# A change to a kernel

A Trainium2 kernel in raw Bass. Each change is traced through the code before it is run; then its result is given, and at the end why.

## The inputs

From the reference program:

~~~python
D_MODEL = 1024
BATCH = 1
SEQ = 256
DEPTH = 2
HEAD_DIM = 64
N_HEAD_SLOTS = D_MODEL // HEAD_DIM
MIX_WIDTH = N_HEAD_SLOTS * HEAD_DIM
HEADS_PER_MIXER = N_HEAD_SLOTS // 2
KV_HEADS = 2
GROUP = HEADS_PER_MIXER // KV_HEADS
HQ = HEADS_PER_MIXER * HEAD_DIM
KVW = KV_HEADS * HEAD_DIM
Q_BLOCK = 128
NSA_CMP_LEN = 32
NSA_CMP_STRIDE = 16
NSA_SEL_LEN = 64
NSA_SEL_TOP = 8
NSA_WINDOW = 512
NSA_FORCE = 1e4
SWA_WINDOW = 128
MOBA_BLOCK = 256
MOBA_TOP = 3
MOBA_Q_CHUNK = 32
REL_BUCKETS = 32
REL_MAX_DIST = 128
D_FF = ((8 * D_MODEL // 3 + 255) // 256) * 256
RMS_EPS = 1e-6
NEG = -1e30
AB_WIDTH = HQ + 6 * KVW + 3 * HEADS_PER_MIXER + HQ + 2 * KVW
CD_WIDTH = HQ + 2 * KVW + 3 * HQ
N_EVEN = (DEPTH + 1) // 2
N_ODD = DEPTH // 2
DEPTH_2 = 1
MIX_WIDTH_2 = D_MODEL
ATTN_WIDTH = MIX_WIDTH_2 // 2
N_Q_HEADS = ATTN_WIDTH // HEAD_DIM
N_KV_HEADS = 2
KV_WIDTH = N_KV_HEADS * HEAD_DIM
TOK_WIDTH = MIX_WIDTH_2 - ATTN_WIDTH
N_TOK_HEADS = TOK_WIDTH // HEAD_DIM
CHUNK = 128
def setup_inputs(seed=0):
    out = dict(first_inputs(seed))
    for name, value in second_inputs(seed + 1).items():
        if name != "x":
            out[name + "_2"] = value
    return out
def setup_inputs(seed=0):
    import zlib
    import numpy as np
    out = dict(_drawn_inputs(seed))
    spreads = {}
    factors = {'swa_sinks': 8.0,
     'b_ada_2': 5.744,
     'g_norm1_2': 5.083,
     'g_q_2': 8.0,
     'g_k_2': 8.0,
     'g_tok_v_2': 8.0,
     'b_s_2': 8.0,
     'g_attn_out_2': 7.397,
     'g_tok_out_2': 7.247,
     'g_norm2_2': 5.274,
     'b_conv_2': 8.0}
    for name, (base, spread) in spreads.items():
        noise = np.random.default_rng([zlib.crc32(name.encode()), seed]).standard_normal(out[name].shape)
        drawn = base * np.exp(spread * noise) if base else spread * noise
        out[name] = __import__('jax').numpy.asarray(drawn.astype(out[name].dtype))
    for name, factor in factors.items():
        out[name] = (out[name] * factor).astype(out[name].dtype)
    return out
~~~

## The kernel

This version passes the check below. Parts that the changes do not touch are left out, as marked.

~~~python
import math
from contextlib import ExitStack
import numpy as np
import concourse.bass as bass
from concourse import mybir
F32 = mybir.dt.float32
F32R = mybir.dt.float32r
ALU = mybir.AluOpType
ACT = mybir.ActivationFunctionType
AX = mybir.AxisListType.X
P = 128
D = 1024
KT = D // P
S = 256
QT = S // P
HD = 64
H = 8
G = 2
FF = 2816
FT = FF // P
REL = 32
NCMP, CLEN, CSTR = 15, 32, 16
EPS = 1e-6
BIG = 1e30
UW = 1024
COPIES = 16
RING = 6
MW = 3 * D
MC = MW // 2
AB_UNITS, CD_UNITS, SB_UNITS = 24, 27, 24
FFN_UNITS = 3 * FT
BASE = {}
# ... lines 33 to 37 left out
N_UNITS = _p
CONST = {}
# ... lines 40 to 45 left out
CONST_COLS = _c
EARLY = {}
# ... lines 48 to 51 left out
EARLY_COLS = _c
PARAM = {}
# ... lines 54 to 59 left out
PARAM_COLS = _c
def rel_bucket(dist):
    n = np.maximum(dist, 0)
    nf = np.maximum(n, 1).astype(np.float32)
    large = 16 + (np.log(nf / np.float32(16)) / np.float32(math.log(8.0)) * np.float32(16)).astype(np.int32)
    return np.where(n < 16, n, np.minimum(large, 31))
# ... lines 66 to 68 left out
    def put(name, a, to=c, where=CONST):
        at, n = where[name]
        a = np.asarray(a, np.float32).reshape(a.shape[0], -1)
        assert a.shape[1] == n, name
        to[:a.shape[0], at:at + n] = a
# ... lines 74 to 120 left out
class Count:
    def __init__(self, sem):
        self.sem, self.n, self.i, self.per = sem, 0, None, 0
    def inc(self, ins):
        ins.then_inc(self.sem, 1)
        self.n += 1
        return ins
    def now(self):
        return self.n if self.i is None else self.i * self.per + self.n
    def enter(self, i, per):
        self.i, self.per, self.first = i, per, self.n
    def leave(self, turns):
        assert self.n - self.first == self.per, (self.n - self.first, self.per)
        self.n = self.first + turns * self.per
        self.i = None
def build_program(nc, A):
    with ExitStack() as ctx:
        def sb(name, shape, dt=F32):
            return ctx.enter_context(nc.sbuf_tensor(name, shape, dt))
        def sem(name):
            return ctx.enter_context(nc.semaphore(name))
# ... lines 142 to 159 left out
        tt = otok[:, :, :].rearrange("p q (k s) -> p (q k) s", s=S)
        sn = sb("sn", [P, 2, 512])
        pr = sb("pr", [P, 2, 512])
        pt = sb("pt", [P, 2, 512])
        sq = sb("sq", [P, 2, 512])
        lnms = sb("lnms", [P, S])
        rstd = sb("rstd", [P, S])
# ... lines 167 to 189 left out
        bank = [ctx.enter_context(nc.psum_tensor(f"bank{i}", [P, 512], F32)) for i in range(8)]
        def const(name, rows=P):
            at, n = CONST[name]
            return con[0:rows, at:at + n]
        def param(name, rows=P):
            at, n = PARAM[name]
            return par[0:rows, at:at + n]
        def early_const(name, rows=P):
            at, n = EARLY[name]
            return early[0:rows, at:at + n]
        ident, ones = const("ident"), const("ones")
# ... lines 201 to 228 left out
        sq_ready = sem("sq_ready")
        sq_used = sem("sq_used")
        pair_ready = sem("pair_ready")
# ... lines 232 to 296 left out
        NORMS = ["A0", "B0", "A1", "B1", "A2", "B2", "A3", "B3", "A4", "A5", "A6"]
        MISC = ["table", "bc", "mod0a", "cmpk", "kcT", "cmpv", "vrep", "mod0g", "cscore", "gates", "gatesT", "cpt0",
# ... lines 299 to 302 left out
        NPROJ = {"ab": 16, "cd": 18, "sb": 14}
        VALUES = {"ab": (range(13, 16), 0), "cd": (range(13, 18), 3), "sb": (range(5, 10), 8)}
        ATT = {"ab": [(0, 5, 2, 0, 0), (8, 5, 3, 1, 0), (16, 9, 4, 2, 8)], "cd": [(24, 0, 4, 0, 0)],
               "sb": [(32, 0, 4, 0, None)]}
        gates_f = sq[0:24, 0, S:2 * S]
        MIX_ORDER = (2, 3, 0, 1)
        def mix_src(b):
            if b < 2:
                return sn[:, b, :]
            return proj[:, 5 + 2 * (b - 2):7 + 2 * (b - 2), :].rearrange("p a s -> p (a s)")
        def slot_of(a):
            return 0 if 24 <= a < 32 else a % 2
        def slot_freed(a):
            return a if 24 <= a < 32 else a - 1
        def proj_bank(phase, e):
            last = NPROJ[phase] - e
            return bank[4 + e % 2] if last > 2 else bank[4 - last]
# ... lines 320 to 325 left out
        def mod_jobs(m):
            return [(m, k, n * MC, MC) for k in range(KT) for n in range(2)]
        JOBS = ([(0, k, n * D, D) for n in range(2) for k in range(KT)] + [(0, k, 2 * D, D) for k in range(KT)]
                + mod_jobs(1) + mod_jobs(2) + mod_jobs(3) + mod_jobs(4) + mod_jobs(5))
        JOBS_AT_START = 2 * KT
        JOBS_END = [JOBS_AT_START + KT + 2 * KT * m for m in range(6)]
        assert JOBS_END[-1] == len(JOBS)
        SHARED_JOBS = range(4, 11)
        def jobs_done(phase, e):
            if phase == "ab":
                return JOBS_AT_START + min(KT, e + 1) + min(SHARED_JOBS[0], max(0, e - 9))
            at = JOBS_END[2 if phase == "cd" else 4]
            n = NPROJ[phase]
            if phase == "cd":
                return at + min(10, (e * 5 + 5) // 8)
            return at + min(n // 2, (e + 1) // 2) if e < 100 else at + min(16, n // 2 + (e - 99))
        start_slots = ([acc0[:, 2 * D:3 * D], sn[:, :, :].rearrange("p a b -> p (a b)"),
                        pr[:, :, :].rearrange("p a b -> p (a b)")]
                       + [modbuf[:, :, :].rearrange("p a b -> p (a b)")[:, n * D:(n + 1) * D] for n in range(3)]
                       + [otok[:, q, :] for q in range(QT)]
                       + [vt[:, :, :, :].rearrange("p q a b -> p (q a b)")[:, 0:D]])
        SLOTS = len(start_slots)
        def job_value(q):
            return 16 * ((q - JOBS_AT_START) // 2 + 1)
        def job_buffer(q):
            width = JOBS[q][3]
            if q < JOBS_AT_START:
                return start_slots[q % SLOTS], start_full[q % SLOTS], 16 * (q // SLOTS + 1)
            return modbuf[:, q % 2, 0:width], mod_full[q % 2], job_value(q)
        mod_src = [A["mod_w"][m] for m in range(4)] + [A["w_ada"][:, 0:MW], A["w_ada"][:, MW:2 * MW]]
        def cls(p):
            return p % 3, p // 3 + 1
        def wait_unit(eng, p):
            c, n = cls(p)
            eng.wait_ge(unit_used[c], n)
        Y_UNIT = {"ab": BASE["ab"] + 16, "cd": BASE["cd"] + 18, "sb": BASE["sb"] + 14}
        FIDX = {"f0": 0, "f1": 1, "f2": 2}
        def wait_y(eng, phase, b):
            if phase in Y_UNIT:
                wait_unit(eng, Y_UNIT[phase] + 2 * b + 1)
            elif b < 3:
                eng.wait_ge(y_ready, 3 * FIDX[phase] + b + 1)
            else:
                wait_unit(eng, BASE[phase] + 3 * FT - 1)
        def bcast(ap, shape):
            return ap.broadcast_to(shape)
        def add_pairs(eng, tensor_tensor, norm):
            n = NORMS.index(norm)
            for b in range(4):
                eng.wait_ge(sq_ready, 4 * n + b + 1)
                tensor_tensor(sq[:, b % 2, 0:S], sq[:, b % 2, 0:S], sq[:, b % 2, S:2 * S],
                              ALU.add).then_inc(pair_ready, 1)
        def do_job(eng, ops, q):
            m, k, col, width = JOBS[q]
            src, landed, value = job_buffer(q)
            eng.wait_ge(landed, value)
            dst = acc0[:, col:col + width]
            cc = cvec[:, 0, :] if m < 4 else csil[:, :]
            if q >= 1:
                eng.wait_ge(mod_used, q)
            if k == 0:
                ops.tensor_scalar(dst, src, cc[:, 0:1], None, ALU.mult).then_inc(mod_used, 1)
            else:
                ops.scalar_tensor_tensor(out=dst, in0=src, scalar=cc[:, k:k + 1], in1=dst,
                                         op0=ALU.mult, op1=ALU.add).then_inc(mod_used, 1)
        block = ctx.enter_context(nc.Block())
        @block.sync
        def _(sp):
            def load_unit(p, b=None, i=None):
                if p >= N_UNITS and i is None:
                    return
                c, n = cls(p)
                slot = p % RING
                if i is None:
                    if p >= RING:
                        sp.wait_ge(lo_ready[c], n - 2)
                    src = A["weights"][p]
                else:
                    sp.wait_ge(lo_ready[c], i * 2 + (n - 2))
                    src = A["weights"][bass.ds(i * RING + p, 1)].rearrange("o p n -> (o p) n")
                sp.dma_start(raw[:, slot, :], src).then_inc(raw_full[slot], 16)
            def load_job(q):
                m, k, col, width = JOBS[q]
                depth = SLOTS if q < JOBS_AT_START else 2
                if q >= depth:
                    sp.wait_ge(mod_used, q - depth + 1)
                dst, landed, _ = job_buffer(q)
                sp.dma_start(dst, mod_src[m][k * P:(k + 1) * P, col:col + width]).then_inc(landed, 16)
# ... lines 414 to 452 left out
            def ffn(base, m):
                def step(t, i=None, jobs=False):
# ... lines 455 to 460 left out
                    if jobs:
# ... lines 462 to 464 left out
                        src = mod_src[m][bass.ds(i * P, P), n * MC:(n + 1) * MC]
                        sp.dma_start(modbuf[:, q % 2, :], src).then_inc(mod_full[q % 2], 16)
                step(0)
                step(1)
# ... lines 469 to 473 left out
            def jobs_between(phase, e, done):
                up = (jobs_done(phase, e) if e < NPROJ[phase] else done if e < NPROJ[phase] + 2 else
                      JOBS_END[5] if phase == "sb" else min(done + 2, JOBS_END[3]))
                for q in range(done, up):
                    load_job(q)
                return up
# ... lines 480 to 492 left out
            for b in range(4):
                sp.wait_ge(out_ready, b + 1)
                sp.dma_start(A["out"][:, 2 * b:2 * b + 2, :], tt[:, 2 * b:2 * b + 2, :]).then_inc(out_stored, 16)
            sp.wait_ge(out_stored, 64)
        @block.gpsimd
        def _(pool):
            def split_low(b, par_=None, i=None):
                slot = 3 * (b % 2) + 2
                n = b + 1
                pool.wait_ge(hi_ready[2], n if i is None else i * 2 + n)
                nc.gpsimd.tensor_tensor(wL[:, slot, :], raw[:, slot, :], wH[:, slot, :].bitcast(F32),
                                        ALU.subtract).then_inc(lo_ready[2], 1)
            nc.gpsimd.memset(strips[:, :, :], 0.0).then_inc(cw_zero, 1)
            nc.gpsimd.memset(epst[:, :], EPS).then_inc(eps_ready, 1)
            def plain(first, last):
                for b in range(first, last):
                    split_low(b)
            def looped(b0):
                with pool.Fori(0, 8) as i:
                    split_low(b0, i=i)
                    split_low(b0 + 1, i=i)
            def zero_acc1():
                nc.gpsimd.memset(acc1, 0.0).then_inc(acc_zero, 1)
            def pairs(norm):
                add_pairs(pool, nc.gpsimd.tensor_tensor, norm)
            f0, cd, f1, sb0, f2 = (BASE[f] // 3 for f in ("f0", "cd", "f1", "sb", "f2"))
            pairs("A0")
            plain(0, 6)
            for n in SHARED_JOBS:
                q = JOBS_END[0] + n
                _, _, col, width = JOBS[q]
                pool.wait_ge(job_scaled, 2 * (n - SHARED_JOBS[0] + 1))
                pool.wait_ge(mod_used, q)
                acc = acc0[:, col:col + width]
                nc.gpsimd.tensor_tensor(acc, acc, modbuf[:, q % 2, :], ALU.add).then_inc(mod_used, 1)
            plain(6, f0 + 1)
            pairs("A1")
            wait_y(pool, "ab", 3)
            zero_acc1()
            plain(f0 + 1, f0 + 3)
# ... lines 533 to 536 left out
            pairs("A3")
            wait_y(pool, "cd", 3)
            zero_acc1()
            plain(f1 + 1, f1 + 3)
# ... lines 541 to 550 left out
        def _(act):
            chain = Count(act_done)
            def link(ins):
                chain.inc(ins)
                act.wait_ge(chain.sem, chain.now())
            class Cursor:
                at = 0
            hi = Cursor()
            def split_high(p, i=None):
                c, n = cls(p)
                slot = p % RING
                if i is None:
                    act.wait_ge(raw_full[slot], 16 * (p // RING + 1))
                    if p >= RING:
                        act.wait_ge(unit_used[c], n - 2)
                else:
                    act.wait_ge(raw_full[slot], i * 16 + 16 * (p // RING + 1))
                    act.wait_ge(unit_used[c], i * 2 + (n - 2))
                nc.scalar.activation(wH[:, slot, :], raw[:, slot, :], ACT.Copy).then_inc(hi_ready[c], 1)
            def split_upto(n):
                while hi.at < min(n, N_UNITS):
                    split_high(hi.at)
                    hi.at += 1
            def norm_rstd(n):
                act.wait_ge(sq_used, 4 * n + 4)
                link(nc.scalar.activation(lnms[:, :], bank[6][:, 0:S], ACT.Ln, bias=epst[:, 0:1], scale=1.0 / D))
                nc.scalar.activation(rstd[:, :], lnms[:, :], ACT.Exp, scale=-0.5).then_inc(rstd_ready, 1)
            def squares(n, ready, src):
                for b in range(4):
                    ready(b)
                    if 4 * n + b >= 2:
                        act.wait_ge(sq_used, 4 * n + b - 1)
                    nc.scalar.activation(sq[:, b % 2, :], src(b), ACT.Square).then_inc(sq_ready, 1)
            def norm_a(a, split_first=False):
                n = NORMS.index(f"A{a}")
                squares(n, lambda b: act.wait_ge(x_landed, 16) if a == 0 else act.wait_ge(x_ready, 4 * a - 4 + b + 1),
                        lambda b: xfl[:, b * 512:(b + 1) * 512])
                norm_rstd(n)
                if split_first:
                    split_upto(2)
                if a < 6:
                    for b in range(4):
                        act.wait_ge(hf_ready, 4 * a + b + 1)
                        if b == 0:
                            act.wait_ge(misc_taken, misc[f"mod{a}a"] + 1)
                        for k in range(2 * b, 2 * b + 2):
                            last = nc.scalar.activation(hH[:, k, :], tt[:, k, :], ACT.Identity,
                                                        bias=mv[:, a, k:k + 1])
                        last.then_inc(hH_ready, 1)
            def norm_b(i, phase):
                n = NORMS.index(f"B{i}")
                squares(n, lambda b: wait_y(act, phase, b), lambda b: bank[b][:, :])
                norm_rstd(n)
            def take_proj(phase, e, dst, scale=1.0, func=ACT.Copy):
                wait_unit(act, BASE[phase] + e)
                nc.scalar.activation(dst, proj_bank(phase, e)[:, 0:S], func, scale=scale).then_inc(proj_done, 1)
            def take_value(phase, e, func=ACT.Copy):
                tiles, first = VALUES[phase]
                n = first + e - tiles[0]
                if e - tiles[0] >= 2:
                    act.wait_ge(v_turned, n - 1)
                take_proj(phase, e, sq[:, n % 2, 0:S], func=func)
            def exp_rows(a, buf, src_banks=None):
                act.wait_ge(neg_ready, a + 1)
                if src_banks is None:
                    cuts = ((0, P), (P, 3 * P))
                else:
                    cuts = ((0, S), (S, 2 * S))
                for q, (lo, up) in enumerate(cuts):
                    src = sn[:, buf, lo:up] if src_banks is None else src_banks[:, lo:up]
                    last = nc.scalar.activation(pr[:, buf, lo:up], src, ACT.Exp, bias=nm[:, a, q:q + 1],
                                                scale=-1.0, accum_out=sm[:, a, q:q + 1])
                last.then_inc(prob_ready, 1)
            def oT_high(o0, n=4):
                for b in range(n):
                    act.wait_ge(oT_psum, o0 + b + 1)
                    nc.scalar.activation(hHf[:, b * 512:(b + 1) * 512], bank[4 + b % 2][:, :],
                                         ACT.Copy).then_inc(oTH_ready, 1)
            def ffn(phase, norm):
                base = BASE[phase]
                g0 = TILE0[phase]
                def step(t, i=None):
                    def at(n, per):
                        return n if i is None else i * per + n
# ... lines 635 to 643 left out
                    else:
# ... lines 645 to 650 left out
                        act.wait_ge(conv_ready, at(t + 1, 2))
                        nc.scalar.activation(sn[:, t % 2, 0:S], pr[:, t % 2, 0:S], ACT.Silu).then_inc(silu_ready, 1)
                    act.wait_ge(af_ready, at(g0 + t + 1, 2))
                    if t >= 2:
# ... lines 655 to 677 left out
            for e in range(16):
                split_upto(min(e + 5, 27))
                if e == 12:
                    act.wait_ge(cmp_sub, 1)
                    nc.scalar.activation(pr[:, 0, 0:S], sn[:, 0, 0:S], ACT.Exp, scale=-1.0).then_inc(cmp_exp, 1)
                if e == 15:
                    act.wait_ge(misc_psum, misc["cpt1"] + 1)
# ... lines 685 to 695 left out
            def scale_half(n, half):
                q = JOBS_END[0] + n
                _, k, col, width = JOBS[q]
                src, landed, value = job_buffer(q)
                cols = slice(half * width // 2, (half + 1) * width // 2)
                act.wait_ge(landed, value)
                nc.scalar.activation(src[:, cols], src[:, cols], ACT.Copy,
                                     scale=cvec[:, 0, k:k + 1]).then_inc(job_scaled, 1)
# ... lines 704 to 731 left out
            for h in range(H + 1):
# ... lines 733 to 735 left out
                if h < H:
                    act.wait_ge(zabs_ready, h + 1)
                    link(nc.scalar.activation(stick_sp[h % 2], stick_sp[h % 2], ACT.Exp, scale=-1.0))
                    nc.scalar.activation(stick_sp[h % 2], stick_sp[h % 2], ACT.Ln,
                                         bias=ones[:, 0:1]).then_inc(zlog_ready, 1)
                if h >= 1:
                    act.wait_ge(fw_ready, h)
# ... lines 743 to 753 left out
            for e in range(14):
                split_upto(min(base + e + 5, end + 3))
                if e < 5:
                    take_proj("sb", e, proj[:, e, :])
                    act.wait_ge(proj_done, PROJ0["sb"] + e + 1)
                    nc.scalar.activation(tt[:, e, :], proj[:, e, :], ACT.Square).then_inc(qk_sq, 1)
                elif e == 5:
                    take_value("sb", e)
                    act.wait_ge(qk_ms, 5)
                    for n, src in enumerate((bank[2][:, :], bank[3][:, :], bank[6][:, 0:S])):
                        dst = qk_rs[n]
                        link(nc.scalar.activation(dst, src, ACT.Ln, bias=epst[:, 0:1], scale=1.0 / HD))
                        nc.scalar.activation(dst, dst, ACT.Exp, scale=-0.5).then_inc(qk_rstd, 1)
                elif e < 10:
                    take_value("sb", e, func=ACT.Gelu_apprx_tanh)
                else:
                    if e == 13:
                        nc.scalar.preload_act_table_set("natural_log_exp_and_others")
                        act.wait_ge(tokv_ms, 1)
                        link(nc.scalar.activation(small[:, 16:32], small[:, 0:16], ACT.Ln, bias=epst[:, 0:1],
                                                  scale=1.0 / HD))
                        nc.scalar.activation(small[:, 32:48], small[:, 16:32], ACT.Exp, scale=-0.5
                                             ).then_inc(tokv_rstd, 1)
                        exp_rows(32, 0, bank[4])
                        exp_rows(33, 1, bank[5])
                    take_proj("sb", e, proj[:, e - 5, :], func=ACT.Gelu_apprx_tanh)
            nc.scalar.preload_act_table_set("natural_log_exp_and_others")
            for a in range(34, 40):
                if a >= 34:
                    act.wait_ge(pt_psum, a - 1)
                exp_rows(a, a % 2, bank[4 + a % 2])
            act.wait_ge(tokms, 1)
            link(nc.scalar.activation(lnms[:, :], bank[2][:, 0:S], ACT.Ln, bias=epst[:, 0:1], scale=1.0 / 512))
            nc.scalar.activation(rstd[:, :], lnms[:, :], ACT.Exp, scale=-0.5).then_inc(tokrstd, 1)
            def mix_high(n):
                b = MIX_ORDER[n]
                act.wait_ge(mixf_ready, n + 1)
                nc.scalar.activation(hHf[:, b * 512:(b + 1) * 512], mix_src(b), ACT.Copy).then_inc(mixH_ready, 1)
            mix_high(0)
            mix_high(1)
            act.wait_ge(otok_ready, 3)
            for q in range(QT):
                link(nc.scalar.activation(sn[:, q, :], otok[:, q, 0:512], ACT.Square,
                                          accum_out=small[:, 48 + q:49 + q]))
            link(nc.scalar.activation(small[:, 50:52], small[:, 48:50], ACT.Ln, bias=epst[:, 0:1], scale=1.0 / 512))
# ... lines 799 to 807 left out
        def _(dve):
            chain = Count(dve_done)
            def link(ins):
                chain.inc(ins)
                dve.wait_ge(chain.sem, chain.now())
            class Cursor:
                at = 0
                job = 0
            lo = Cursor()
            V = nc.vector
            def split_low(p, i=None):
                c, n = cls(p)
                slot = p % RING
                dve.wait_ge(hi_ready[c], n if i is None else i * 2 + n)
                V.tensor_tensor(wL[:, slot, :], raw[:, slot, :], wH[:, slot, :].bitcast(F32),
                                ALU.subtract).then_inc(lo_ready[c], 1)
            def split_upto(n):
                while lo.at < min(n, N_UNITS):
                    if lo.at % 3 != 2:
                        split_low(lo.at)
                    lo.at += 1
            def jobs_upto(n):
                while lo.job < n:
                    do_job(dve, V, lo.job)
                    lo.job += 1
            def take(name):
                dve.wait_ge(misc_psum, misc[name] + 1)
            def taken(ins):
                ins.then_inc(misc_taken, 1)
            def mod_vector(m, name, lo_=0, up=24):
                take(name)
                taken(V.tensor_tensor(mv[:, m, lo_:up], bank[7][:, lo_:up], modb[:, m, lo_:up], ALU.add))
                dve.wait_ge(misc_taken, misc[name] + 1)
                if lo_ == 0:
                    w = normw[:, 2 * m if m < 4 else 8 + (m - 4), :]
                    link(V.scalar_tensor_tensor(out=sc1[:, m, :], in0=mv[:, m, KT:2 * KT], scalar=1.0, in1=w,
                                                op0=ALU.add, op1=ALU.mult))
                if up == 24:
                    if m < 4:
                        link(V.tensor_tensor(gw1[:, m, :], mv[:, m, 2 * KT:24], normw[:, 2 * m + 1, :], ALU.mult))
                    else:
                        link(V.tensor_copy(gw1[:, m, :], mv[:, m, 2 * KT:24]))
            def norm_a(a):
                n = NORMS.index(f"A{a}")
                scale = sc1[:, a, :] if a < 6 else normw[:, 10, :]
                if 1 <= a < 6:
                    mod_vector(a, f"mod{a}a", 0, 16)
                dve.wait_ge(rstd_ready, n + 1)
                def lower(b):
                    dve.wait_ge(hH_ready, 4 * a + b + 1)
                    for k in range(2 * b, 2 * b + 2):
                        last = V.scalar_tensor_tensor(out=hL[:, k, :], in0=tt[:, k, :], scalar=mv[:, a, k:k + 1],
                                                      in1=hH[:, k, :].bitcast(F32), op0=ALU.add, op1=ALU.subtract)
                    last.then_inc(h_ready, 1)
                for b in range(4):
                    for k in range(2 * b, 2 * b + 2):
                        last = V.scalar_tensor_tensor(out=tt[:, k, :], in0=x[:, k, :], scalar=scale[:, k:k + 1],
                                                      in1=rstd[:, :], op0=ALU.mult, op1=ALU.mult)
                    last.then_inc(hf_ready if a < 6 else out_ready, 1)
                    if a < 6 and b >= 1:
                        lower(b - 1)
                if a < 6:
                    lower(3)
                if 1 <= a < 6:
                    mod_vector(a, f"mod{a}g", 16, 24)
            def norm_b(i, m):
                add_pairs(dve, V.tensor_tensor, f"B{i}")
                dve.wait_ge(rstd_ready, NORMS.index(f"B{i}") + 1)
                for b in range(4):
                    link(V.tensor_tensor(tt[:, 2 * b:2 * b + 2, :],
                                         bank[b][:, :].rearrange("p (k s) -> p k s", k=2),
                                         bcast(rstd[:, :].unsqueeze(1), [P, 2, S]), ALU.mult))
                    for k in range(2 * b, 2 * b + 2):
                        last = V.scalar_tensor_tensor(out=x[:, k, :], in0=tt[:, k, :], scalar=gw1[:, m, k:k + 1],
                                                      in1=x[:, k, :], op0=ALU.mult, op1=ALU.add)
                    last.then_inc(x_ready, 1)
            def residual(phase, m):
                for b in range(4):
                    wait_y(dve, phase, b)
                    for k in range(2 * b, 2 * b + 2):
                        last = V.scalar_tensor_tensor(out=x[:, k, :], in0=bank[b][:, (k % 2) * S:(k % 2 + 1) * S],
                                                      scalar=gw1[:, m, k:k + 1], in1=x[:, k, :],
                                                      op0=ALU.mult, op1=ALU.add)
                    last.then_inc(x_ready, 1)
            def values(phase, e):
                tiles, first = VALUES[phase]
                if e - 1 in tiles:
                    col = e - 1 - tiles[0]
                    n = first + col
                    dve.wait_ge(v_turned, n + 1)
                    V.tensor_copy(vt[:, :, col, :], bank[n % 2][:, 0:S].rearrange("p (q n) -> p q n", q=QT)
                                  ).then_inc(v_ready, 1)
            def neg_scores(a, strip, first=3e38):
                dve.wait_ge(scores_psum, a + 1)
                if a >= 2:
                    dve.wait_ge(prob_ready, slot_freed(a))
                bk = bank[4 + slot_of(a)]
                V.tensor_tensor_reduce(sn[:, slot_of(a), 0:P], bk[:, 0:P], strips[:, strip, P:S], 1.0, first,
                                       ALU.add, ALU.min, nm[:, a, 0:1])
                V.tensor_tensor_reduce(sn[:, slot_of(a), P:3 * P], bk[:, P:3 * P], strips[:, strip, :], 1.0, first,
                                       ALU.add, ALU.min, nm[:, a, 1:2]).then_inc(neg_ready, 1)
            def take_pt(a, width=384):
                dve.wait_ge(pt_psum, a + 1)
                if a >= 2:
                    dve.wait_ge(pv_done, slot_freed(a))
                V.tensor_copy(pt[:, slot_of(a), 0:width], bank[6 + slot_of(a)][:, 0:width]).then_inc(pt_ready, 1)
            def row_factor(a0, gate):
                link(V.reciprocal(rg[:, :, :], sm[:, a0:a0 + H, :]))
                if gate is not None:
                    gates = gt[:, :, :].rearrange("p q (h j) -> p j h q", j=3)[:, gate]
                    link(V.tensor_tensor(rg[:, :, :], rg[:, :, :], gates, ALU.mult))
            def take_o(j, a0, col, signal=None):
                dve.wait_ge(pv_done, a0 + H)
                for q in range(QT):
                    dst = otok[:, q, col:col + 512].rearrange("p (h d) -> p h d", d=HD)
                    src = bank[2 * (j % 2) + q][:, :].rearrange("p (h d) -> p h d", d=HD)
                    ins = V.tensor_tensor(dst, src, bcast(rg[:, :, q:q + 1], [P, H, HD]), ALU.mult)
                    if q == QT - 1 and signal is not None:
                        ins.then_inc(signal, 1)
                    else:
                        link(ins)
            def add_o(j, part):
# ... lines 930 to 942 left out
                else:
                    V.tensor_tensor(dst, dst, tmp, ALU.add).then_inc(o_taken, 1)
                    dve.wait_ge(o_taken, j + 1)
            def oT_low(o0):
                for b in range(4):
                    dve.wait_ge(oTH_ready, o0 + b + 1)
                    V.tensor_tensor(hLf[:, b * 512:(b + 1) * 512], bank[4 + b % 2][:, :],
                                    hHf[:, b * 512:(b + 1) * 512].bitcast(F32), ALU.subtract).then_inc(oT_ready, 1)
            def ffn(phase, m):
                base = BASE[phase]
                g0 = TILE0[phase]
                def step(t, i=None, jobs=False):
                    def at(n, per):
                        return n if i is None else i * per + n
# ... lines 957 to 981 left out
                    if jobs:
# ... lines 983 to 988 left out
                        V.scalar_tensor_tensor(out=half, in0=modbuf[:, q % 2, :], scalar=cc[:, bass.ds(i, 1)],
                                               in1=half, op0=ALU.mult, op1=ALU.add).then_inc(mod_used, 1)
                step(0)
                step(1)
# ... lines 993 to 1028 left out
            def compressed_input(e, n):
                dve.wait_ge(proj_done, e + 1)
                base_ap = proj[:, e, :]
                win = bass.AP(base_ap.tensor, base_ap.offset, [list(base_ap.ap[0]), [1, CLEN], [CSTR, NCMP]])
                V.tensor_tensor(sn[:, n, :].rearrange("p (l n) -> p l n", n=16)[:, :, 0:NCMP], win,
                                bcast(param("pe").unsqueeze(2), [P, CLEN, NCMP]), ALU.add).then_inc(kpe_ready, 1)
            for e in range(16):
                split_upto(min(e + 5, 27))
# ... lines 1037 to 1118 left out
            V.tensor_tensor(sinkx[:, :, :], nm[:, 16:24, :], bcast(param("sinks").unsqueeze(2), [P, H, QT]),
                            ALU.add).then_inc(sink_in, 1)
            dve.wait_ge(sink_exp, 1)
            dve.wait_ge(prob_ready, 24)
# ... lines 1123 to 1145 left out
            def stick_in(h):
                dve.wait_ge(z_psum, h + 1)
                if h >= 2:
                    dve.wait_ge(fw_ready, h - 1)
                link(V.tensor_tensor(stick_z_buf[h % 2], bank[5][:, 0:384], mask, ALU.add))
                if h >= 2:
                    dve.wait_ge(suf_psum, h - 1)
                V.scalar_tensor_tensor(out=stick_sp[h % 2], in0=stick_z_buf[h % 2], scalar=-1.0,
                                       in1=stick_z_buf[h % 2], op0=ALU.mult, op1=ALU.max).then_inc(zabs_ready, 1)
            values("cd", 18)
            for s in range(H + 1):
# ... lines 1157 to 1160 left out
                if s >= 1:
# ... lines 1162 to 1165 left out
                    V.tensor_tensor(stick_w[h % 2], bank[7][:, 0:384], stick_z_buf[h % 2],
                                    ALU.add).then_inc(fw_ready, 1)
                    take_pt(24 + h)
                if s < H:
                    dve.wait_ge(zlog_ready, s + 1)
                    V.scalar_tensor_tensor(out=stick_sp[s % 2], in0=stick_z_buf[s % 2], scalar=0.0,
                                           in1=stick_sp[s % 2], op0=ALU.max, op1=ALU.add).then_inc(sp_ready, 1)
            dve.wait_ge(prob_ready, 32)
            row_factor(24, None)
# ... lines 1175 to 1189 left out
            def token_values():
                dve.wait_ge(tokv_rstd, 1)
                for q in range(QT):
                    v3 = vt[:, q, 1:5, :].rearrange("p a b -> p (a b)").rearrange("p (h d) -> p h d", d=HD)
                    link(V.tensor_tensor(v3, v3, bcast(small[:, 32 + 8 * q:40 + 8 * q].unsqueeze(2), [P, H, HD]),
                                         ALU.mult))
                    V.tensor_tensor(v3, v3, bcast(param("gtokv").unsqueeze(1), [P, H, HD]),
                                    ALU.mult).then_inc(tokv_ready, 1)
            def block_min(a):
                dve.wait_ge(scores_psum, a + 1)
                V.tensor_reduce(nm[:, a, :], bank[4 + a % 2][:, :].rearrange("p (q n) -> p q n", q=QT), AX,
                                ALU.min).then_inc(neg_ready, 1)
            link(V.tensor_scalar(qgain[:, 0:1], param("gqk")[:, 0:1], -0.125, None, ALU.mult))
            for e in range(14):
# ... lines 1204 to 1212 left out
                if e == 9:
                    for n, tiles in enumerate(qk_tiles):
# ... lines 1215 to 1220 left out
                        link(V.tensor_tensor(tiles, tiles, cos, ALU.mult))
                        V.tensor_tensor(tiles, tiles, rot, ALU.add).then_inc(qk_done, 1)
                if e == 11:
                    dve.wait_ge(v_ready, 13)
# ... lines 1225 to 1227 left out
                    V.tensor_reduce(small[:, 0:16], sn[:, :, :].rearrange("p q (h d) -> p (q h) d", d=HD), AX,
                                    ALU.add).then_inc(tokv_ms, 1)
                if e >= 12:
                    block_min(20 + e)
# ... lines 1232 to 1234 left out
            def token_mixed(t):
                dve.wait_ge(tok_psum, t + 1)
                u = proj[:, 5 + t, :]
                if t == 0:
                    dve.wait_ge(proj_done, PROJ0["sb"] + 14)
                bs = bcast(param("bs")[:, t * P:(t + 1) * P].unsqueeze(1), [P, QT, P])
                dst = sn[:, t % 2, 0:S]
                link(V.tensor_tensor(dst.rearrange("p (c n) -> p c n", c=QT),
                                     bank[2 + t % 2][:, 0:S].rearrange("p (c n) -> p c n", c=QT), bs, ALU.add))
                link(V.tensor_tensor(u, dst, u, ALU.mult))
                V.tensor_tensor(sq[:, t // 2, (t % 2) * S:(t % 2 + 1) * S], u, u, ALU.mult).then_inc(tok_ready, 1)
            for a in range(32, 40 + 1):
                if 34 <= a < 40:
# ... lines 1248 to 1262 left out
            def mix_low(n):
                b = MIX_ORDER[n]
                dve.wait_ge(mixH_ready, n + 1)
                V.tensor_tensor(hLf[:, b * 512:(b + 1) * 512], mix_src(b),
                                hHf[:, b * 512:(b + 1) * 512].bitcast(F32), ALU.subtract).then_inc(oT_ready, 1)
# ... lines 1268 to 1293 left out
        def _(pe):
            mm = nc.tensor.matmul
            def unit_ready(p, i=None):
                c, n = cls(p)
                pe.wait_ge(lo_ready[c], n if i is None else i * 2 + n)
            def three(out, lhs_h, lhs_l, rhs_h, rhs_l, start, stop):
                mm(out, lhs_h, rhs_h, start=start, stop=False, skip_group_check=True)
                mm(out, lhs_h, rhs_l, start=False, stop=False, skip_group_check=True)
                return mm(out, lhs_l, rhs_h, start=False, stop=stop, skip_group_check=True)
            def misc_free(name):
                if misc[name] > 0:
                    pe.wait_ge(misc_taken, misc[name])
            def sum_squares(n, fill=None):
                if n >= 1:
                    pe.wait_ge(rstd_ready, n)
                for b in range(4):
                    if b >= 1 and fill is not None:
                        fill(b)
                    pe.wait_ge(pair_ready, 4 * n + b + 1)
                    mm(bank[6][:, 0:S], ones, sq[:, b % 2, 0:S], start=(b == 0), stop=(b == 3),
                       skip_group_check=True).then_inc(sq_used, 1)
            def mod_columns(cols, acc):
                for j in cols:
                    last = mm(bank[7][:, j:j + P], acc[:, j * P:(j + 1) * P], ones, start=True, stop=True,
                              skip_group_check=True)
                return last
            def mod_sum(name, cols, acc):
                misc_free(name)
                mod_columns(cols, acc).then_inc(misc_psum, 1)
            def project(phase, e, first_h=None):
                p = BASE[phase] + e
                if e >= 2:
                    pe.wait_ge(proj_done, PROJ0[phase] + e - 1)
                unit_ready(p)
                slot = p % RING
# ... lines 1329 to 1331 left out
                for k in range(KT):
                    if first_h is not None and k % 2 == 0:
                        pe.wait_ge(h_ready, first_h + k // 2 + 1)
                    last = three(out, H3[:, k], L3[:, k], hH[:, k], hL[:, k], k == 0, k == KT - 1)
                last.then_inc(unit_used[p % 3], 1)
            def turn_values(phase, e):
                tiles, first = VALUES[phase]
                if e - 1 in tiles:
                    n = first + e - 1 - tiles[0]
                    pe.wait_ge(proj_done, PROJ0[phase] + e)
                    if n - first >= 2:
                        pe.wait_ge(v_ready, n - 1)
                    for q in range(QT):
                        last = nc.tensor.transpose(bank[n % 2][:, q * P:(q + 1) * P],
                                                   sq[:, n % 2, q * P:(q + 1) * P], ident)
                    last.then_inc(v_turned, 1)
            def y_unit(phase, m, p, extra=()):
# ... lines 1349 to 1362 left out
            def keep_clock(bk, n):
                for _ in range(n):
                    mm(bk[:, 384:512], ident, ones, start=True, stop=True, skip_group_check=True)
            def transposes(a, cuts):
                pe.wait_ge(prob_ready, a + 1)
                if a >= 2:
                    pe.wait_ge(pt_ready, slot_freed(a))
                for n in range(cuts):
                    last = nc.tensor.transpose(bank[6 + slot_of(a)][:, n * P:(n + 1) * P], pr[:, slot_of(a), n * P:(n + 1) * P],
                                               ident)
                last.then_inc(pt_psum, 1)
            def pv(a, h, j, vcol):
                pe.wait_ge(pt_ready, a + 1)
                g = h // 4
                v = [vt[:, kt, vcol, g * HD:(g + 1) * HD] for kt in range(QT)]
                o = [bank[2 * (j % 2) + q][:, h * HD:(h + 1) * HD] for q in range(QT)]
                w = pt[:, slot_of(a), :]
                mm(o[0], w[:, 0:P], v[0], start=True, stop=True, skip_group_check=True)
                mm(o[1], w[:, P:2 * P], v[0], start=True, stop=False, skip_group_check=True)
                mm(o[1], w[:, 2 * P:3 * P], v[1], start=False, stop=True, skip_group_check=True).then_inc(pv_done, 1)
            def turn_otok(o0, phase_n, tiles=8):
                pe.wait_ge(otok_ready, phase_n)
                for b in range(tiles // 2):
                    if b >= 2:
                        pe.wait_ge(oT_ready, o0 + b - 1)
                    for n in range(2):
                        for q in range(QT):
                            f = 2 * b + n
                            last = nc.tensor.transpose(bank[4 + b % 2][:, n * S + q * P:n * S + (q + 1) * P],
                                                       otok[:, q, f * P:(f + 1) * P], ident)
                    last.then_inc(oT_psum, 1)
            def norm_sums(name):
                sum_squares(NORMS.index(name))
            def norm_sums_with(name, m, acc):
                pe.wait_ge(mod_used, JOBS_END[m])
                misc_free(f"mod{m}a")
                mod_columns(range(10), acc)
                def between(b):
                    last = mod_columns(range(8 + 2 * b, 10 + 2 * b), acc)
                    if b == 3:
                        last.then_inc(misc_psum, 1)
                sum_squares(NORMS.index(name), between)
                mod_sum(f"mod{m}g", range(16, 24), acc)
            def ffn(phase, a):
                base = BASE[phase]
                g0 = TILE0[phase]
                def gate_up(t, i=None, first=False):
                    def at(n, per):
                        return n if i is None else i * per + n
# ... lines 1412 to 1432 left out
                def down(t, i=None):
                    p = base + 3 * t + 2
                    unit_ready(p, i)
                    pe.wait_ge(aL_ready, g0 + t + 1 if i is None else i * 2 + (g0 + t + 1))
                    slot = p % RING
                    for m in range(KT):
                        out = bank[m // 2][:, (m % 2) * S:(m % 2 + 1) * S]
                        last = three(out, wH[:, slot, m * P:(m + 1) * P], wL[:, slot, m * P:(m + 1) * P],
                                     aH[:, t % 2, :], aL[:, t % 2, :], t == 0 and m % 2 == 0, t == FT - 1)
                        if t == FT - 1 and m in (1, 3, 5):
                            last.then_inc(y_ready, 1)
                    last.then_inc(unit_used[2], 1)
# ... lines 1445 to 1456 left out
            def scores(a, h, qtile, ktile):
                r = slice((h // 4) * HD, (h // 4 + 1) * HD)
                q, k = proj[r, qtile + h % 4, :], proj[r, ktile, :]
                bk = bank[4 + slot_of(a)]
                mm(bk[:, 0:P], q[:, 0:P], k[:, 0:P], start=True, stop=True, skip_group_check=True)
                mm(bk[:, P:3 * P], q[:, P:2 * P], k, start=True, stop=True,
                   skip_group_check=True).then_inc(scores_psum, 1)
# ... lines 1464 to 1481 left out
            def compress(name, n):
                pe.wait_ge(cw_landed, 32 * (n + 1))
                pe.wait_ge(kpe_ready, n + 1)
                misc_free(name)
                win = sn[:, n, :].rearrange("p (l n) -> p l n", n=16)
                for l in range(CLEN):
                    last = mm(bank[7][0:NCMP, 0:P], win[:, l, 0:NCMP], cw[:, :, l, :], start=(l == 0),
                              stop=(l == CLEN - 1))
                last.then_inc(misc_psum, 1)
# ... lines 1491 to 1582 left out
            def stick_z(h):
                r = slice((h % 2) * HD, (h % 2 + 1) * HD)
                q, k = proj[r, 5 + h // 2, :], proj[r, 9 + h // 2, :]
                bk = bank[5]
                if h >= 1:
                    pe.wait_ge(zabs_ready, h)
                mm(bk[:, 0:S], k[:, 0:P], q, start=True, stop=True, skip_group_check=True)
                mm(bk[:, S:3 * P], k[:, P:S], q[:, P:S], start=True, stop=True,
                   skip_group_check=True).then_inc(z_psum, 1)
# ... lines 1592 to 1601 left out
            def stick_suffix(h):
                pe.wait_ge(sp_ready, h + 1)
                if h >= 1:
                    pe.wait_ge(fw_ready, h)
                bk, w = bank[7], stick_sp[h % 2]
                mm(bk[:, S:3 * P], const("tri"), w[:, S:3 * P], start=True, stop=True, skip_group_check=True)
                mm(bk[:, 0:S], const("tri"), w[:, 0:S], start=True, stop=False, skip_group_check=True)
                mm(bk[:, P:S], const("neg1"), w[:, S:3 * P], start=False, stop=True,
                   skip_group_check=True).then_inc(suf_psum, 1)
            def stick_out(h):
                pe.wait_ge(w_ready, h + 1)
                v = [vt[:, kt, 1 + h // 2, (h % 2) * HD:(h % 2 + 1) * HD] for kt in range(QT)]
                o = [bank[2 + q][:, h * HD:(h + 1) * HD] for q in range(QT)]
                w = stick_w[h % 2]
                mm(o[0], w[:, 0:P], v[0], start=True, stop=True, skip_group_check=True)
                mm(o[1], w[:, P:S], v[0], start=True, stop=False, skip_group_check=True)
                mm(o[1], w[:, S:3 * P], v[1], start=False, stop=True, skip_group_check=True).then_inc(stick_pv, 1)
# ... lines 1619 to 1642 left out
            def block_scores(h):
                a = 32 + h
                r = slice((h // 4) * HD, (h // 4 + 1) * HD)
                q, k = proj[r, h % 4, :], proj[r, 4, :]
                mm(bank[4 + a % 2][:, 0:S], q[:, 0:P], k, start=True, stop=True, skip_group_check=True)
                mm(bank[4 + a % 2][:, S:2 * S], q[:, P:S], k, start=True, stop=True,
                   skip_group_check=True).then_inc(scores_psum, 1)
# ... lines 1650 to 1723 left out
def kernel(**inputs):
# ... lines 1725 to 1730 left out
    def columns(at, w, cols):
        for n in range(len(cols) // P):
            sel = w[:, cols[n * P:(n + 1) * P]]
            units[at + n] = sel.reshape(KT, P, P).transpose(1, 0, 2).reshape(P, UW)
        return at + len(cols) // P
# ... lines 1736 to 1768 left out
    def tiles(v):
        return v.reshape(-1, P).T
    params = np.zeros((P, PARAM_COLS), np.float32)
    def put(name, v, rows=P, at=0):
        c0 = PARAM[name][0] + at
        params[:rows, c0:c0 + v.shape[1]] = v
# ... lines 1775 to 1785 left out
    put("gqk", np.tile(a["g_q_2"][0], 2)[:, None])
    put("gqk", np.tile(a["g_k_2"][0], 2)[:, None], at=1)
    put("gtokv", np.tile(a["g_tok_v_2"], (P, 1)))
    put("sinks", np.tile(a["swa_sinks"], (P, 1)))
    put("pe", np.tile(a["nsa_cmp_pe"][0].T, (2, 1)))
# ... lines 1791 to 1815 left out
    aps = {n: nc.dram_tensor(f"in_{n}", v.shape, F32, kind="ExternalInput").ap() for n, v in arrays.items()}
    aps["table"] = nc.dram_tensor("bias_table", (COPIES, 16, 512), F32, kind="Internal").ap()
    aps["out"] = nc.dram_tensor("out_dram", (P, KT, S), F32, kind="ExternalOutput").ap()
# ... lines 1819 to 1823 left out
~~~

## The check

Each version is built for the chip and then run in the instruction-level simulator with its race detector on. The run must end, and the outputs must be finite and agree with the reference within bounds. A version can fail by a data race, a semaphore race, a deadlock, NaN or inf, wrong values, a read of memory that it has not written, or a refusal by the build. The simulator fills memory that was never written with NaN and refuses most reads of bytes that still belong to an earlier tile.

## Change 1, to the kernel above

~~~diff
--- before.py
+++ after.py
@@ -369,12 +369,16 @@
                 wait_unit(eng, BASE[phase] + 3 * FT - 1)
         def bcast(ap, shape):
             return ap.broadcast_to(shape)
-        def add_pairs(eng, tensor_tensor, norm):
+        def squares_buffer(n, b):
+            return pr[:, b - 2, :] if NORMS[n][0] == "B" and b >= 2 else sq[:, b % 2, :]
+        def add_pairs(eng, tensor_tensor, norm, chunks=range(4)):
             n = NORMS.index(norm)
-            for b in range(4):
+            for b in chunks:
+                buf = squares_buffer(n, b)
                 eng.wait_ge(sq_ready, 4 * n + b + 1)
-                tensor_tensor(sq[:, b % 2, 0:S], sq[:, b % 2, 0:S], sq[:, b % 2, S:2 * S],
-                              ALU.add).then_inc(pair_ready, 1)
+                if b == 3:
+                    eng.wait_ge(pair_ready, 4 * n + 3)
+                tensor_tensor(buf[:, 0:S], buf[:, 0:S], buf[:, S:2 * S], ALU.add).then_inc(pair_ready, 1)
         def do_job(eng, ops, q):
             m, k, col, width = JOBS[q]
             src, landed, value = job_buffer(q)
@@ -514,7 +518,7 @@
             def zero_acc1():
                 nc.gpsimd.memset(acc1, 0.0).then_inc(acc_zero, 1)
             def pairs(norm):
-                add_pairs(pool, nc.gpsimd.tensor_tensor, norm)
+                add_pairs(pool, nc.gpsimd.tensor_tensor, norm, range(3))
             f0, cd, f1, sb0, f2 = (BASE[f] // 3 for f in ("f0", "cd", "f1", "sb", "f2"))
             pairs("A0")
             plain(0, 6)
@@ -578,9 +582,11 @@
             def squares(n, ready, src):
                 for b in range(4):
                     ready(b)
-                    if 4 * n + b >= 2:
+                    if NORMS[n][0] == "B":
+                        act.wait_ge(sq_used, 4 * n)
+                    elif 4 * n + b >= 2:
                         act.wait_ge(sq_used, 4 * n + b - 1)
-                    nc.scalar.activation(sq[:, b % 2, :], src(b), ACT.Square).then_inc(sq_ready, 1)
+                    nc.scalar.activation(squares_buffer(n, b), src(b), ACT.Square).then_inc(sq_ready, 1)
             def norm_a(a, split_first=False):
                 n = NORMS.index(f"A{a}")
                 squares(n, lambda b: act.wait_ge(x_landed, 16) if a == 0 else act.wait_ge(x_ready, 4 * a - 4 + b + 1),
@@ -769,13 +775,13 @@
                 else:
                     if e == 13:
                         nc.scalar.preload_act_table_set("natural_log_exp_and_others")
+                        exp_rows(32, 0, bank[4])
+                        exp_rows(33, 1, bank[5])
                         act.wait_ge(tokv_ms, 1)
                         link(nc.scalar.activation(small[:, 16:32], small[:, 0:16], ACT.Ln, bias=epst[:, 0:1],
                                                   scale=1.0 / HD))
                         nc.scalar.activation(small[:, 32:48], small[:, 16:32], ACT.Exp, scale=-0.5
                                              ).then_inc(tokv_rstd, 1)
-                        exp_rows(32, 0, bank[4])
-                        exp_rows(33, 1, bank[5])
                     take_proj("sb", e, proj[:, e - 5, :], func=ACT.Gelu_apprx_tanh)
             nc.scalar.preload_act_table_set("natural_log_exp_and_others")
             for a in range(34, 40):
@@ -850,6 +856,8 @@
             def norm_a(a):
                 n = NORMS.index(f"A{a}")
                 scale = sc1[:, a, :] if a < 6 else normw[:, 10, :]
+                if a > 0:
+                    add_pairs(dve, V.tensor_tensor, f"A{a}", (3,))
                 if 1 <= a < 6:
                     mod_vector(a, f"mod{a}a", 0, 16)
                 dve.wait_ge(rstd_ready, n + 1)
@@ -873,10 +881,16 @@
             def norm_b(i, m):
                 add_pairs(dve, V.tensor_tensor, f"B{i}")
                 dve.wait_ge(rstd_ready, NORMS.index(f"B{i}") + 1)
+                first = chain.n
+                def scaled(b):
+                    chain.inc(V.tensor_tensor(tt[:, 2 * b:2 * b + 2, :],
+                                              bank[b][:, :].rearrange("p (k s) -> p k s", k=2),
+                                              bcast(rstd[:, :].unsqueeze(1), [P, 2, S]), ALU.mult))
+                scaled(0)
                 for b in range(4):
-                    link(V.tensor_tensor(tt[:, 2 * b:2 * b + 2, :],
-                                         bank[b][:, :].rearrange("p (k s) -> p k s", k=2),
-                                         bcast(rstd[:, :].unsqueeze(1), [P, 2, S]), ALU.mult))
+                    if b < 3:
+                        scaled(b + 1)
+                    dve.wait_ge(chain.sem, first + b + 1)
                     for k in range(2 * b, 2 * b + 2):
                         last = V.scalar_tensor_tensor(out=x[:, k, :], in0=tt[:, k, :], scalar=gw1[:, m, k:k + 1],
                                                       in1=x[:, k, :], op0=ALU.mult, op1=ALU.add)
@@ -1310,7 +1324,7 @@
                     if b >= 1 and fill is not None:
                         fill(b)
                     pe.wait_ge(pair_ready, 4 * n + b + 1)
-                    mm(bank[6][:, 0:S], ones, sq[:, b % 2, 0:S], start=(b == 0), stop=(b == 3),
+                    mm(bank[6][:, 0:S], ones, squares_buffer(n, b)[:, 0:S], start=(b == 0), stop=(b == 3),
                        skip_group_check=True).then_inc(sq_used, 1)
             def mod_columns(cols, acc):
                 for j in cols:
~~~

### Trace

1. Hunks in order.
- `squares_buffer(n, b)`: for norms named B, chunks 2 and 3 live in `pr[:, 0, :]` and `pr[:, 1, :]`; everything else stays in `sq[:, b % 2, :]`. `add_pairs` gains `chunks` and, at b = 3, a wait on `pair_ready` ≥ 4n+3.
- Pool `pairs`: passes `range(3)`, so Pool adds chunks 0, 1, 2 only.
- ACT `squares`: B norms wait `sq_used` ≥ 4n; A norms keep the old wait; the output goes to `squares_buffer`.
- ACT at sb e = 13: `exp_rows(32..33)` move ahead of the `tokv_ms` wait and the `small` work.
- DVE `norm_a`: `if a > 0:` adds chunk 3 of norm A{a}.
- DVE `norm_b`: the `tt` multiplies run one chunk ahead, with `dve.wait_ge(chain.sem, first + b + 1)`.
- PE `sum_squares`: the moving operand becomes `squares_buffer(n, b)[:, 0:S]`.

2. Who increments `pair_ready`, per norm? `NORMS` starts A0, B0, A1, B1, so the indices are A0 = 0, B0 = 1, A1 = 2. PE waits `pair_ready` ≥ 4n+b+1, so every norm must add exactly 4.
- B0 (n = 1): `add_pairs(dve, V.tensor_tensor, f"B{i}")` with the default `range(4)` gives four.
- A1 (n = 2): Pool `pairs("A1")` gives chunks 0, 1, 2 (three increments); DVE `norm_a(1)` gives chunk 3. Total four.
- A6: `a > 0` holds, so DVE supplies chunk 3 as well.
- A0 (n = 0): Pool `pairs("A0")` runs b = 0, 1, 2. DVE `norm_a(0)` meets `if a > 0:` with a = 0 and skips. Total three.

3. Does any unprinted line supply A0's chunk 3? Lines left out are the same before and after. The hunk offsets agree with that: +4 after the first, still +4 at Pool and at `squares`, +6 at e = 13, +6 at `norm_a`, +8 at `norm_b`, +14 at `sum_squares`, so no hunk that changes the line count is missing. Before the change Pool supplied all four A0 increments with the fixed `for b in range(4)`, and `add_pairs` had no `chunks` argument. An additional old A0 call on another engine would have added the pairs twice and put the count at 8. Nothing unchanged can therefore be the missing fourth increment.

4. Following A0 by value.
- ACT `squares(0, ...)`: b = 0 and b = 1 issue after `x_landed`; b = 2 waits `sq_used` ≥ 1; b = 3 waits `sq_used` ≥ 2. `sq_ready` reaches 4.
- Pool: b = 0, 1, 2 wait `sq_ready` ≥ 1, 2, 3, and `pair_ready` goes 1, 2, 3. Pool moves on to `plain(0, 6)`.
- PE `sum_squares(0)`: b = 0, 1, 2 pass on `pair_ready` 1, 2, 3 and `sq_used` becomes 3. At b = 3 PE waits `pair_ready` ≥ 4 and the value is 3.
- ACT `norm_rstd(0)` waits `sq_used` ≥ 4, with the value at 3. `rstd_ready` stays 0.
- DVE `norm_a(0)` waits `rstd_ready` ≥ 1.

5. Could a later norm's increment release PE by accident? The next ones are DVE's B0, whose `add_pairs` first waits `sq_ready` ≥ 5. ACT produces that only in `squares(1, ...)`, in order behind `norm_rstd(0)`. DVE itself stands at `rstd_ready` ≥ 1 ahead of B0. Pool's next call is `pairs("A1")`, whose first wait is `sq_ready` ≥ 9. ACT stays at 4. No engine can increment `pair_ready` again, so PE, ACT and DVE wait in a ring: PE for a fourth pair, ACT for PE, DVE for ACT. This holds on every schedule.

6. Does something invalid come before that point? For A0 `squares_buffer(0, b)` is `sq[:, b % 2, :]`, the same bytes as before. Chunk 2 rewrites `sq[:, 0, :]` only after `sq_used` ≥ 1, meaning PE's read of chunk 0 has finished. The increments of `pair_ready` all come from Pool in that stretch, and the b = 3 wait is never reached. No race or bad read arises there.

7. Remaining places. Is the split counter ordered in A1? DVE's `eng.wait_ge(pair_ready, 4 * n + 3)` holds its increment until Pool's three have fired, so waits for 9, 10 and 11 are met by Pool and 12 by DVE. In B norms the same wait sees DVE's own three. That construction is ordered.

8. B norms in `pr`: could a previous reader still be active? Chunk 2 is written after `wait_y(act, phase, 2)`, which follows PE's y matmuls, and PE's earlier reads of `pr`, `transposes` among them, come ahead of those matmuls. The `sq_used` ≥ 4n wait covers the previous norm's `sq` reads. Both `pr` halves are [P, 512] fp32, the same width as `sq`'s. Legal for ACT, DVE and PE operands in SBUF.

9. `norm_b` chain: with `first = chain.n`, `scaled(0)` makes first+1 and `scaled(1)` first+2. At b = 0 the wait is first+1, at b = 2 it is first+3 after `scaled(3)` was issued, at b = 3 it is first+4 with no further issue. Each consumer of `tt[:, 2b:2b+2]` waits for its producer, which matters because the Trainium skill warns that a same-engine read after write on VectorE is not made safe by the DRAIN. The wait closes it.

10. e = 13 reorder: `exp_rows(32)` and `exp_rows(33)` wait `neg_ready` ≥ 33 and ≥ 34, from DVE `block_min` at e = 12 and e = 13. `tokv_ms` is incremented at DVE's e = 11, earlier in its queue. Whether DVE waits `tokv_rstd` ahead of `block_min(33)` turns on lines left out (1232 to 1234 and around), so this is left undecided. It lies far behind step 5.

11. Weighing: one fault is certain and met in the very first norm: A0's chunk 3 has no adder, `pair_ready` stops at 3 against a wait for 4. The reorder of step 10 is at most a possible fault, later. The forecast is a hang in norm A0, with PE, ACT and DVE waiting for ever.

Verdict before the run: it deadlocks (chance of passing: 2 in 100).

### Result

The version deadlocked.

~~~text
DeadlockException: Deadlock detected!
simulate(): machine quiescent with 23 timeline(s) still parked — deadlock:
  core 0 I-2346: parked on SemWait { wait: SyncWait { sync_type: semaphore, id: 110, ant_name: Some("hi_ready0"), wait_mode: sem_ge_imm, wait_value: Some(1), wait_reg: None }, receive_overhead_ns: 7 }
  core 0 I-3941: parked on SemWait { wait: SyncWait { sync_type: semaphore, id: 142, ant_name: Some("pair_ready"), wait_mode: sem_ge_imm, wait_value: Some(4), wait_reg: None }, receive_overhead_ns: 29 }
  core 0 I-709: parked on SemWait { wait: SyncWait { sync_type: semaphore, id: 112, ant_name: Some("hi_ready2"), wait_mode: sem_ge_imm, wait_value: Some(1), wait_reg: None }, receive_overhead_ns: 35 }
[cut]
~~~

## Trying a fix

Steps 2 and 4 found it. I-3941 is parked on `pair_ready` ≥ 4, norm A0's fourth pair. Pool's `range(3)` removed it and DVE's `if a > 0:` supplies none. Pool must keep all four chunks for A0, needing no left-out DVE order. The message is cut.

~~~diff
--- before.py
+++ after.py
@@ -519,5 +519,5 @@
                 nc.gpsimd.memset(acc1, 0.0).then_inc(acc_zero, 1)
             def pairs(norm):
-                add_pairs(pool, nc.gpsimd.tensor_tensor, norm, range(3))
+                add_pairs(pool, nc.gpsimd.tensor_tensor, norm, range(4) if norm == "A0" else range(3))
             f0, cd, f1, sb0, f2 = (BASE[f] // 3 for f in ("f0", "cd", "f1", "sb", "f2"))
             pairs("A0")
~~~

Pool now brings `pair_ready` to 4 in A0, which lets `sq_used` reach 4 and ACT set `rstd_ready`. Its added wait for 3 at b = 3 is met by its own earlier increments. Later A norms keep three pairs from Pool and one from DVE. The remaining risk is a fault the first norm hid, in the `pr` buffers of B norms or the reorder at e = 13. Both read as ordered in the printed code, so a pass is likely. Chance of passing: 86 in 100.

The patched version passed the check.

The run confirms that A0's missing pair was the fault and that no second one lay behind it in the simulator; the patched version was not run on a chip. The patch cures the fault and gives up nothing: A0's chunk 3 stays on Pool, as before the change. By the count alone, any engine may supply A0's fourth pair. Dropping `if a > 0:` in `norm_a` would likely hang all the same. The message suggests that the Vector engine waits on `hi_ready0` before it reaches `norm_a(0)`, and ACT likely raises that semaphore only after `norm_rstd`, which needs the fourth pair. The try's "Both read as ordered in the printed code" says too much of the reorder at e = 13: step 10 had left its order undecided, because it turns on left-out lines. No hunk was tested alone.

## Why change 1 failed

The rule comes from PE's `pe.wait_ge(pair_ready, 4 * n + b + 1)`: the increments of each norm must total four, whichever engines make them. Before the change, the fixed `for b in range(4)` on Pool protected A0. The repair restores the addition together with its increment. By the code's counts a chip would hang too (not run), because no engine could supply the increment.

The trace in hindsight. The forecast was right, and by the real cause: steps 2 and 4 decided it. One detail is likely false. Step 5 says "DVE itself stands at `rstd_ready` ≥ 1", and step 4 ends with the same wait. The message shows a wait on `hi_ready0` ≥ 1, and among the printed lines only the Vector engine's `split_low` waits on that semaphore, so it likely stopped there first; the order rests on left-out lines. The hang follows anyway, because ACT's splits likely sit behind `norm_rstd`. Step 10's doubt about the moved `exp_rows` is settled for the simulator: the patched version keeps that order and does not deadlock. Steps 7 to 9 also cover code that passed unchanged.

To carry over. When one chunk of a shared loop moves to another engine under a condition, total the semaphore increments for every caller, the first and last instances included, against the count its waiter expects.
